# A change to a kernel

A Trainium2 kernel in raw Bass. Each change is traced through the code before it is run; then its result is given, and at the end why.

## The inputs

From the reference program:

~~~python
D_MODEL = 1024
BATCH = 1
SEQ = 512
DEPTH = 1
N_META = 16
FOURIER_GROUPS = 4
FOURIER_GROUP_DIM = 128
FOURIER_WIDTH = FOURIER_GROUPS * FOURIER_GROUP_DIM
CONV_HEADS = 8
CONV_HEAD_DIM = 64
CONV_WIDTH = CONV_HEADS * CONV_HEAD_DIM
CONV_TAPS = 3
N_BRANCHES = 2
D_FF = 2816
RMS_EPS = 1e-6
IN_COLS = FOURIER_WIDTH + 3 * CONV_WIDTH + N_BRANCHES * D_MODEL
DILATED_PATTERNS = ((128, 1), (512, 4), (2048, 16))
N_GROUPS = len(DILATED_PATTERNS)
HEADS_PER_GROUP = 4
N_HEADS_A = N_GROUPS * HEADS_PER_GROUP
HEAD_DIM = 128
QKV_WIDTH = N_HEADS_A * HEAD_DIM
ATTN_OUT = HEADS_PER_GROUP * HEAD_DIM
CONV_DIM = D_MODEL
CONV_WIDTH_2 = 31
FFN_CONV_WIDTH = 3
N_BUCKETS = 32
MAX_DISTANCE = 2048
IN_WIDTH = 3 * QKV_WIDTH + 2 * CONV_DIM + 2 * D_MODEL
LN_EPS = 1e-5
NEG_INF = -1e30
_drawn_inputs = setup_inputs
def setup_inputs(seed=0):
    out = dict(first_inputs(seed))
    for name, value in second_inputs(seed + 1).items():
        if name != "x":
            out[name + "_2"] = value
    return out
def setup_inputs(seed=0):
    import zlib
    import numpy as np
    out = dict(_drawn_inputs(seed))
    spreads = {}
    factors = {'b_gates': 8.0,
     'conv_b_mix': 7.19,
     'g_mix_post': 3.018,
     'g_ffn_pre': 2.872,
     'conv_b_ffn': 5.981,
     'g_ffn_post': 14.79,
     'b_gate_2': 38.48,
     'conv_ln_b_2': 55.926,
     'ffn_conv_b_2': 23.197,
     'rel_bias_2': 3.258,
     'conv_dw_b_2': 31.187,
     'conv_ln_g_2': 23.206,
     'norm_mix_pre_2': 4.672,
     'norm_mix_post_2': 17.342,
     'norm_ffn_pre_2': 4.257,
     'norm_ffn_post_2': 19.8}
    for name, (base, spread) in spreads.items():
        noise = np.random.default_rng([zlib.crc32(name.encode()), seed]).standard_normal(out[name].shape)
        drawn = base * np.exp(spread * noise) if base else spread * noise
        out[name] = __import__('jax').numpy.asarray(drawn.astype(out[name].dtype))
    for name, factor in factors.items():
        out[name] = (out[name] * factor).astype(out[name].dtype)
    return out
~~~

## The kernel

This version passes the check below. Parts that the changes do not touch are left out, as marked.

~~~python
from contextlib import ExitStack
import numpy as np
import concourse.bass as bass
from concourse import mybir
P = 128
D = 1024
KD = D // P
SEQ = 512
N_META = 16
L1 = N_META + SEQ
CUT = 12
N1 = L1 - CUT
H1 = N1 // 2
FW = 512
KF = FW // P
# ... lines 16 to 20 left out
HEADS = 4
GROUPS = ((128, 1), (512, 4), (2048, 16))
NG = len(GROUPS)
QB = SEQ // P
# ... lines 25 to 31 left out
PIECE = KD * P
PHASES = (
    ("u", 4, 4, 0), ("c", 4, 4, 0), ("v", 4, 4, 0), ("b", 4, 4, 0), ("gates1", 16, 16, 0),
    ("branches1", 8, 16, 16), ("out1", 8, 8, 0), ("up1", 44, 44, 0), ("down1", 24, 8, 0),
    ("glu", 16, 16, 0), ("heads", 52, 52, 0),
    ("attnout", 4, 8, 8), ("pw", 8, 8, 8), ("out2", 8, 8, 0), ("up2", 44, 44, 0), ("down2", 24, 8, 0),
)
C0, T0, G0 = {}, {}, {}
_c = _t = _g = 0
for _name, _dc, _dt, _dg in PHASES:
    C0[_name], T0[_name], G0[_name] = _c, _t, _g
# ... lines 43 to 54 left out
NV = _n
READY = {}
_n = 0
for _name, _w in (("h1", 8), ("yb", 4), ("yf", 4), ("merged", 8), ("h1f", 8), ("f1", KFF), ("x2", 8), ("h2", 8),
                  ("attn", HEADS * QB), ("silu", 8), ("mixed", 8), ("h2f", 8), ("f2", KFF)):
    _n += _w
    READY[_name] = _n
SQ = {name: KD * n for n, name in enumerate(("post1", "post1f", "ln", "post2", "post2f"))}
SQP = {name: KD * n for n, name in enumerate(("pre1", "pre1f", "pre2", "pre2f"))}
NORMS = {"pre1": (L1 // 6, 6), "post1": (N1 // 6, 6), "pre1f": (N1 // 6, 6), "post1f": (P, QB), "pre2": (P, QB),
         "ln": (P, QB), "post2": (P, QB), "pre2f": (P, QB), "post2f": (P, QB)}
NTH = {name: n + 1 for n, name in enumerate(NORMS)}
SLOTS = 9 * HEADS + 16
BLOCK_AT = [9 * (n // QB + 1) + 2 * (n % QB) + 1 for n in range(HEADS * QB)]
TAPS_A_SLOT = 5
V_CONV = 6
TAPS_TO = [min(TAPS_A_SLOT * _s, TAPS * V_CONV) for _s in range(SLOTS + 1)]
CONV_AT = {-(-TAPS * (m + 1) // TAPS_A_SLOT): m for m in range(V_CONV)}
CONV_AT[22], CONV_AT[40] = V_CONV, V_CONV + 1
CONV_AT = dict(sorted(CONV_AT.items()))
CONV_NTH = {m: n for n, m in enumerate(CONV_AT.values())}
# ... lines 76 to 82 stand in the diff
SUMS = 6
def two_block_kernel(nc, x_in, w_in, vec_in, dftc_in, dftp_in, onehot_in, rel_in, out):
    F32, F32R = mybir.dt.float32, mybir.dt.float32r
    ALU = mybir.AluOpType
    ACT = mybir.ActivationFunctionType
    AX = mybir.AxisListType
    ds = bass.ds
    with ExitStack() as ctx:
        def sem(name):
            return ctx.enter_context(nc.semaphore(name))
        at = [(nc.sbuf_base + 63) // 64 * 64]
        def put(name, shape, dt=F32, offset=None):
            size = int(np.prod(shape[1:])) * 4
            if offset is None:
                offset = at[0]
                at[0] += (size + 31) // 32 * 32
            assert offset + size <= nc.sbuf_usable_end, (name, offset + size)
            return nc.alloc_sbuf_tensor_at(name, list(shape), dt, offset=offset)
        raw = put("raw", [P, 2, PIECE])
        whi = put("whi", [P, 2, PIECE], F32R)
        wlo = put("wlo", [P, 2, PIECE], F32R)
# ... lines 104 to 107 left out
        vecs = put("vecs", [P, NV])
# ... lines 109 to 122 left out
        gates1 = put("gates1", [P, 16, N1], offset=big)
        o = big + 16 * N1 * 4
        b_g = put("b_g", [P, KF, N1], offset=o)
        o += KF * N1 * 4
        cin1 = put("cin1", [P, KF, N1 + 2], offset=o)
        o += KF * (N1 + 2) * 4
# ... lines 129 to 138 left out
        o = ut_at + 2 * KD * N1 * 4
        ybh = put("ybh", [P, KF, N1], F32R, offset=o)
        ybl = put("ybl", [P, KF, N1], F32R, offset=o + KF * N1 * 4)
        yfh = put("yfh", [P, KF, N1], F32R, offset=x_at)
        yfl = put("yfl", [P, KF, N1], F32R, offset=x_at + KF * N1 * 4)
        mgh = put("mgh", [P, KD, N1], F32R, offset=ut_at)
        mgl = put("mgl", [P, KD, N1], F32R, offset=ut_at + KD * N1 * 4)
        mix1 = put("mix1", [P, KD, N1], offset=big)
# ... lines 147 to 171 left out
        x2h = put("x2h", [P, KD, SEQ], F32R, offset=o - 2 * HEADS * SEQ * 4)
        x2l = put("x2l", [P, KD, SEQ], F32R, offset=o)
        qkv[0] = put("qkv0", [P, 9, SEQ], offset=o)
        gates2 = put("gates2", [P, 16, SEQ], offset=o)
        ps = ctx.enter_context(nc.psum_tensor("ps", [P, 8, 512], F32))
# ... lines 177 to 182 stand in the diff
        w_landed = [sem("w_landed0"), sem("w_landed1")]
        w_hi = sem("w_hi")
        w_split = sem("w_split")
        w_used = sem("w_used")
        tile_read = sem("tile_read")
        stage_free = sem("stage_free")
        operand_ready = sem("operand_ready")
# ... lines 190 to 213 left out
        dft_done = sem("dft_done")
        dft_even = sem("dft_even")
# ... lines 216 to 237 left out
        def vec(name, n):
            return vecs[:, VCOL[name] + n:VCOL[name] + n + 1] if isinstance(n, int) else vecs[:, ds(n + VCOL[name], 1)]
        def halves(t):
            return t.rearrange("p (h n) -> p h n", h=2)
        def tile_psum(pair, two):
            return ps[:, 2 * pair:2 * pair + 2, 0:H1] if two else ps[:, 2 * pair, :]
        def groups_of(i):
            first = max(i - 1, 0) * P
            w0 = (i + 1) * P - first
            n = (i + 1) * P
            return ((0, 0, first, n), (1, w0, 0, n), (2, w0 + n, 0, n))
        def key_blocks(i):
            return [(g, kb) for g, _, k0, k1 in groups_of(i) for kb in range(k0 // P, k1 // P)]
# ... lines 251 to 253 left out
                act.dma_start(
                    bias[:, (0, 256, 256 + SEQ)[g]:(256, 256 + SEQ, 256 + 2 * SEQ)[g]],
                    bass.AP(bias_copies.tensor, (g * HEADS + j) * P * BIAS_W + P - 1 + x0,
                            [[BIAS_W - 1, P], [1, SEQ - x0]])).then_inc(bias_landed, 16)
# ... lines 258 to 269 stand in the diff
                    sp.dma_start(raw[:, s, :], w_in[ds(it * 2 + s, 1)].rearrange("a p c -> (a p) c")) \
                      .then_inc(w_landed[s], 16)
            for k in range(KD):
                sp.wait_ge(res_ready, 3 * KD + k + 1)
                sp.dma_start(out[:, k, :], res[:, k, N_META:L1]).then_inc(stored, 16)
            sp.wait_ge(stored, 16 * KD)
        @block.gpsimd
        def _(pool):
# ... lines 278 to 283 left out
            pool.memset(cin1[:, :, N1 + 1:N1 + 2], 0.0).then_inc(set_up, 1)
            pool.memset(stage[:, :, N1:N1 + 2], 0.0).then_inc(set_up, 1)
# ... lines 286 to 292 left out
            def add_squares_of_res(name, width):
                for k in range(KD):
                    pool.wait_ge(sqp_ready, SQP[name] + k + 1)
                    if k == 0:
                        pool.tensor_copy(accp[:, 0:width], sq[:, 0, 0:width]).then_inc(sqp_used, 1)
                    else:
                        pool.wait_ge(sqp_used, SQP[name] + k)
                        pool.tensor_tensor(accp[:, 0:width], accp[:, 0:width], sq[:, k % 2, 0:width], ALU.add) \
                            .then_inc(sqp_used, 1)
            def taps_of(m):
                row, product, src = work[:, m % 2 + 2, 0:SEQ], tmp[:, 1, 0:SEQ], cin2[:, m, :]
# ... lines 304 to 308 left out
                with pool.Fori(1, TAPS) as t:
                    weight = vecs[:, ds(t * KD + (VCOL["conv_dw_w_2"] + m), 1)].broadcast_to([P, SEQ])
                    pool.wait_ge(pool_taps, t + t0)
                    pool.tensor_tensor(product, src[:, ds(t, SEQ)], weight, ALU.mult).then_inc(pool_products, 1)
                    pool.wait_ge(pool_products, t + (TAPS - 1) * (m - V_CONV))
                    pool.tensor_tensor(row, row, product, ALU.add).then_inc(pool_taps, 1)
# ... lines 315 to 328 left out
            add_squares_of_res("pre1f", N1)
# ... lines 330 to 335 left out
        def _(pe):
            def three_passes(pair, slot, w_at, k, operand, spans, start, stop):
                hi_part, lo_part = operand
                cols = slice(w_at * P, (w_at + 1) * P)
                for n, (w, xx) in enumerate(((whi, hi_part), (whi, lo_part), (wlo, hi_part))):
                    for h, (a, b) in enumerate(spans):
# ... lines 342 to 365 stand in the diff
                        if k == KD - 1:
                            last.then_inc(w_used, 1)
                    if k >= lag:
                        last = three_passes(1, 1, k - lag, k - lag, operand, spans, k == lag, k == KD + lag - 1)
                    if norm is not None and k == KD + 0:
                        sum_channels(norm, accp)
                    if norm is not None and k == KD + 1:
# ... lines 373 to 379 stand in the diff
            def sum_channels(name, src):
                w, blocks = NORMS[name]
                if src is accp:
                    pe.wait_ge(sqp_used, SQP[name] + KD)
# ... lines 384 to 389 left out
            def spread_inverse(name):
                w, blocks = NORMS[name]
                pe.wait_ge(inv_ready, NTH[name])
                for b in range(blocks):
                    bank, at_ = (STAT, b * w) if blocks == QB else (STAT + b // 3, b % 3 * w)
                    for part in range(2):
                        last = pe.matmul(ps[:, bank, at_:at_ + w], inv[0:w, part, b:b + 1].broadcast_to([w, P]),
                                         ident_r[0:w, 0:w], start=(part == 0), stop=(part == 1))
                last.then_inc(spread_ready, 1)
            def half_piece_tiles(phase, piece, slot, tile, pair, operand, spans):
                pe.wait_ge(w_split, piece + (C0[phase] + 1))
                for a in range(2):
                    pe.wait_ge(tile_read, tile + (T0[phase] + a - 3))
                    last = product(pair + a, slot, 4 * a, 4, 0, operand, spans, True, True)
                last.then_inc(w_used, 1)
            def ffn(up, dn, operand, spans, h_name, f_name, norm):
                one_piece_tiles(up, 2 * KFF, operand, spans, READY[h_name] - KD, norm)
                with pe.Fori(0, KD // 2) as it:
                    for m in range(2):
                        for c in range(3):
                            n = it * 6 + (3 * m + c)
                            slot = (3 * m + c) % 2
                            pe.wait_ge(w_split, n + (C0[dn] + 1))
                            if c == 0:
                                pe.wait_ge(tile_read, it * 2 + (T0[dn] + m - 1))
                            if m == 0:
                                pe.wait_ge(operand_ready, READY[f_name] - KFF + min(KD * (c + 1), KFF))
                            product(m, slot, 0, min(KD, KFF - KD * c), KD * c, (fh, fl), [(0, SEQ)],
                                    c == 0, c == 2).then_inc(w_used, 1)
            all1 = [(0, L1 // 2), (L1 // 2, L1)]
            cut1 = [(CUT, CUT + H1), (CUT + H1, L1)]
            row1 = [(0, H1), (H1, N1)]
# ... lines 422 to 428 left out
            first_two_tiles("u", (xh, xl), all1, 0, "pre1")
            for n in range(2, KF):
                one_piece_tile("u", n, n % 2, (xh, xl), all1)
# ... lines 432 to 435 left out
            for phase, n in (("c", 2), ("v", 2), ("b", 2), ("gates1", 8)):
                with pe.Fori(0, n) as it:
                    for s in range(2):
                        one_piece_tile(phase, it * 2 + s, s, (xh, xl), cut1)
# ... lines 440 to 443 left out
            pe.wait_ge(tile_read, T0["branches1"])
            pe.wait_ge(operand_ready, READY["yb"])
# ... lines 446 to 457 left out
            for g in range(KF):
# ... lines 459 to 461 left out
                if g >= 2:
                    pe.wait_ge(operand_ready, READY["yb"] + g - 1)
                for part in range(2):
                    for r in range(RT):
                        last = pe.matmul(ps[:, 2 * (g % 2) + part, 0:HALF1],
# ... lines 467 to 476 stand in the diff
            ffn("up1", "down1", (xh, xl), cut1, "h1f", "f1", "pre1f")
            sum_channels("post1f", acc)
            spread_inverse("post1f")
            one_piece_tiles("glu", 16, (x2h, x2l), row2, READY["x2"] - KD, "pre2")
            pe.wait_ge(operand_ready, READY["h2"])
# ... lines 482 to 489 left out
            def scores(n):
# ... lines 491 to 494 left out
                for g, at_, k0, k1 in groups_of(i):
                    last = pe.matmul(ps[:, 4 + g, 0:k1 - k0], qkv[j % 2][:, 3 + g, i * P:(i + 1) * P],
                                     qkv[j % 2][:, 6 + g, k0:k1], start=True, stop=True)
# ... lines 498 to 504 left out
            def weigh_values(n):
# ... lines 506 to 508 left out
                if n:
                    pe.wait_ge(operand_ready, READY["h2"] + n)
# ... lines 511 to 515 left out
            def mid_tile(n):
                if n - 1 in BLOCK_AT:
                    turn_probs(BLOCK_AT.index(n - 1))
                if n == MEAN_AT + 2:
                    sum_channels("ln", acc)
                if n == MEAN_AT + 3:
                    spread_inverse("ln")
            for n in range(SLOTS):
                if n - 2 in BLOCK_AT:
                    weigh_values(BLOCK_AT.index(n - 2))
                if n in BLOCK_AT:
                    scores(BLOCK_AT.index(n))
                if n < 9 * HEADS and n % 9 in (3, 4, 5):
                    turn_values(n // 9, n % 9 - 3)
                if n == MEAN_AT:
# ... lines 531 to 533 left out
                one_piece_tile("heads", n, n % 2, (xh, xl), row2, middle=lambda: mid_tile(n))
            pe.wait_ge(tile_read, T0["attnout"])
            pe.wait_ge(rstd_ready, 4)
            with pe.Fori(0, 2) as it:
                for s in range(2):
                    half_piece_tiles("attnout", it * 2 + s, s, it * 4 + 2 * s, 2 * s, (ath, atl), row2)
            one_piece_tiles("pw", KD, (sh, sl), row2, READY["silu"] - KD)
            one_piece_tiles("out2", KD, (xh, xl), row2, READY["mixed"] - KD)
# ... lines 542 to 547 left out
        def _(act):
            def w_to_hi(nth, slot):
                act.wait_ge(w_landed[slot], nth * 16 + 16)
                act.activation(whi[:, slot, :], raw[:, slot, :], ACT.Copy).then_inc(w_hi, 1)
            def piece_used(phase, n):
                act.wait_ge(w_used, n + (C0[phase] + 1))
# ... lines 554 to 569 left out
                                   ACT.Copy).then_inc(rstd_ready, 1)
            def cut_residual(name, gain, a, b, dst, landed=None):
                for k in range(KD):
                    if landed is not None:
                        act.wait_ge(landed[k], 16)
# ... lines 575 to 580 stand in the diff
                root(name)
                keep_rstd(name)
            def staged(phase, n, slot, src, dst, func=ACT.Identity):
                act.wait_ge(stage_free, n + (G0[phase] + 1))
                act.activation(dst, src, func).then_inc(tile_read, 1)
            def ffn(up, dn, last_phase):
                act.preload_act_table(ACT.Gelu_apprx_tanh)
                with act.Fori(0, KFF) as it:
                    for s in range(2):
                        piece_used(up, it * 2 + s)
                        w_to_hi(it + (C0[up] // 2 + 1), s)
# ... lines 592 to 594 left out
                def down_body(it, more):
                    for m in range(2):
                        for c in range(3):
                            n = it * 6 + (3 * m + c)
                            piece_used(dn, n)
                            if c == 2:
                                t = it * 2 + m
                                dst = down[:, t, :] if isinstance(t, int) else \
                                    down[:, ds(t, 1), :].rearrange("p a n -> p (a n)")
                                square(t + SQ["post1f" if dn == "down1" else "post2f"], tile_psum(m, False),
                                       sq[:, m, 0:SEQ])
                                act.activation(dst, tile_psum(m, False), ACT.Identity,
                                               scale=vec("g_ffn_post" if dn == "down1" else "norm_ffn_post_2", t)) \
                                   .then_inc(tile_read, 1)
                            if more or 3 * m + c < 4:
                                w_to_hi(it * 3 + (C0[dn] // 2 + (3 * m + c) // 2 + 1), (3 * m + c) % 2)
# ... lines 611 to 619 left out
                p0 = 4 + 2 * (g % 2)
                act.activation(bias_rows[:, g, :].rearrange("p (h n) -> p h n", h=2),
                               ps[0:NG * HEADS, p0:p0 + 2, 0:BIAS_W // 2], ACT.Copy).then_inc(bias_copied, 1)
            def hi_parts(phase, turns):
                with act.Fori(0, turns) as it:
# ... lines 625 to 635 stand in the diff
            hi_parts("c", 2)
            bias_row(2)
            hi_parts("v", 2)
            hi_parts("b", 2)
            act.preload_act_table(ACT.Sigmoid)
            with act.Fori(0, 8) as it:
                for s in range(2):
                    piece_used("gates1", it * 2 + s)
                    w_to_hi(it + (C0["gates1"] // 2 + 1), s)
                    act.wait_ge(tile_read, it * 2 + (T0["gates1"] + s + 1))
                    dst = gates1[:, ds(it * 2 + s, 1), :].rearrange("p a n -> p (a n)")
                    act.activation(dst, stage[:, s, 0:N1], ACT.Sigmoid, bias=vec("b_gates", it * 2 + s)) \
# ... lines 648 to 658 left out
                    rows_out(g + 1)
                act.wait_ge(dft_done, g + 1)
                act.activation(tmp[:, g % 2, 0:HALF1], ps[:, 2 * (g % 2), 0:HALF1], ACT.Copy).then_inc(dft_even, 1)
            act.wait_ge(gate_used, 18)
            with act.Fori(0, 4) as it:
# ... lines 664 to 670 stand in the diff
                for s in range(2):
                    piece_used("out1", it * 2 + s)
                    square(it * 2 + (SQ["post1"] + s), tile_psum(s, True), halves(sq[:, s, 0:N1]))
                    dst = mix1[:, ds(it * 2 + s, 1), :].rearrange("p a (h n) -> p (a h) n", h=2)
                    act.activation(dst, tile_psum(s, True), ACT.Identity, scale=vec("g_mix_post", it * 2 + s)) \
                       .then_inc(tile_read, 1)
                    w_to_hi(it + (C0["out1"] // 2 + 1), s)
# ... lines 678 to 685 left out
            with act.Fori(0, KD) as it:
                piece_used("glu", it * 2)
                w_to_hi(it + (C0["glu"] // 2 + 1), 0)
                act.wait_ge(h_ready, it + 1)
                act.activation(xh[:, ds(it, 1), 0:SEQ].rearrange("p a n -> p (a n)"), tmp[:, 0, 0:SEQ], ACT.Copy) \
                   .then_inc(h_hi, 1)
                piece_used("glu", it * 2 + 1)
                w_to_hi(it + (C0["glu"] // 2 + 1), 1)
# ... lines 694 to 702 left out
            def exp(n):
                width = P * len(key_blocks(n % QB))
                act.wait_ge(max_ready, n + 1)
                act.activation(probs[:, 0:width], probs[:, 0:width], ACT.Exp, bias=small[:, 0:1],
                               accum_out=small[:, 1:2]).then_inc(exp_ready, 1)
            def turned_probs(n):
                width = P * len(key_blocks(n % QB))
                act.wait_ge(probs_turned, n + 1)
                act.activation(pt[:, 0:width], ps[:, 4:7, :].rearrange("p b n -> p (b n)")[:, 0:width],
# ... lines 712 to 720 left out
            for n in range(SLOTS):
# ... lines 722 to 728 left out
                if MEAN_AT <= n < MEAN_AT + 2:
                    for m in range(4 * (n - MEAN_AT), 4 * (n - MEAN_AT) + 4):
                        act.wait_ge(centred, m + 1)
                        square(SQ["ln"] + m, cin2[:, m, 0:SEQ], sq[:, m % 2, 0:SEQ])
                if n == MEAN_AT + 3:
                    root("ln", 3)
                if n == MEAN_AT + 4:
                    keep_rstd("ln")
                if LN_AT < n <= LN_AT + 2:
                    for m in range(4 * (n - LN_AT - 1), 4 * (n - LN_AT)):
# ... lines 739 to 767 left out
                    staged("pw", it * 2 + s, s, tile_psum(s, False), stage[:, s, 2:2 + SEQ])
# ... lines 769 to 782 left out
        def _(dve):
# ... lines 784 to 796 left out
            def w_to_lo(phase, n, slot):
                dve.wait_ge(w_hi, n + (C0[phase] + 3))
                dve.tensor_tensor(wlo[:, slot, :], raw[:, slot, :], whi[:, slot, :].bitcast(F32),
                                  ALU.subtract).then_inc(w_split, 1)
# ... lines 801 to 808 left out
            def inverse(name):
# ... lines 810 to 815 left out
                dve.tensor_tensor(inv[0:w, 1, 0:blocks], roots[0:w, 1, 0:blocks], inv[0:w, 0, 0:blocks].bitcast(F32),
                                  ALU.subtract).then_inc(inv_ready, 1)
            def cut_lo(name, k, gain, a, b, hi_part, lo_part):
                dve.wait_ge(x_hi, SQP[name] + k + 1)
                dve.scalar_tensor_tensor(out=lo_part(k), in0=res[:, k, a:b], scalar=vec(gain, k),
                                         in1=hi_part(k).bitcast(F32), op0=ALU.mult, op1=ALU.subtract) \
                   .then_inc(operand_ready, 1)
            def to_residual(name, src, a, b, r0, cut=None):
                width = b - a
                inverse(name)
                dve.wait_ge(spread_ready, NTH[name])
                for k in range(KD):
# ... lines 828 to 832 left out
                    else:
                        step(dve.tensor_tensor(halves(row), halves(src(k)), ps[:, STAT:STAT + 2, 0:width // 2],
# ... lines 835 to 837 left out
                    if cut is not None and k:
                        cut(k - 1)
                if cut is not None:
                    cut(KD - 1)
            def scaled(phase, n, slot, dst):
                dve.wait_ge(w_used, n + (C0[phase] + 1))
                dve.tensor_tensor(dst, tile_psum(slot, False), rstd[:, 0:SEQ], ALU.mult).then_inc(tile_read, 1)
            def scaled1(phase, n, slot, dst, by):
                dve.wait_ge(w_used, n + (C0[phase] + 1))
                dve.tensor_tensor(halves(dst), tile_psum(slot, True), halves(by), ALU.mult).then_inc(tile_read, 1)
            def two_taps_more(dst, src, at_, width, w, tile, tiles, last):
                step(dve.scalar_tensor_tensor(out=dst, in0=src(at_, width), scalar=vec(w, tile), in1=dst,
                                              op0=ALU.mult, op1=ALU.add))
                after_step()
                last(dve.scalar_tensor_tensor(out=dst, in0=src(at_ + 2, width), scalar=vec(w, tile + 2 * tiles),
                                              in1=dst, op0=ALU.mult, op1=ALU.add))
            def ffn(up, dn, off, w, b, name, f_name):
                def for_gelu(instruction):
                    instruction.then_inc(a_ready, 1)
                def pair(it):
                    dve.wait_ge(operand_ready, it + (READY[f_name] - KFF))
                    for s in range(2):
                        if up == "up1":
                            scaled1(up, it * 2 + s, s, stage[:, s, 0:N1], rstd[:, 0:N1])
# ... lines 862 to 866 left out
                        step(dve.tensor_scalar(row, stage[:, s, off + 1:off + 1 + SEQ],
# ... lines 868 to 870 left out
                        two_taps_more(row, lambda a, n: stage[:, s, a:a + n], off, SEQ, w, it + s * KFF, 2 * KFF,
# ... lines 872 to 876 left out
                    f_hi = fh[:, ds(it, 1), :].rearrange("p a n -> p (a n)")
                    f_lo = fl[:, ds(it, 1), :].rearrange("p a n -> p (a n)")
                    step(dve.tensor_copy(f_hi, work[:, 3, 0:SEQ]))
                    after_step()
                    dve.tensor_tensor(f_lo, work[:, 3, 0:SEQ], f_hi.bitcast(F32), ALU.subtract) \
                       .then_inc(operand_ready, 1)
                loop(KFF, 7, pair)
# ... lines 884 to 897 left out
            def only_weights(phase, turns):
                def body(it):
                    for s in range(2):
                        w_to_lo(phase, it * 2 + s, s)
# ... lines 902 to 915 stand in the diff
            kept = rstd[:, CUT:L1]
            step(dve.tensor_tensor(acc[:, 0:N1], kept, kept, ALU.mult))
            for n in range(KF):
                dve.wait_ge(w_used, n + 1)
# ... lines 920 to 926 left out
                step(dve.tensor_tensor(folded[:, 1, n, 1:HALF1], ahead, behind, ALU.subtract))
                step(dve.tensor_copy(folded[:, 0, n, 0:HALF1 + 1:HALF1], ut[:, n, 0:HALF1 + 1:HALF1]))
            after_step()
            def value(phase, it):
                for s in range(2):
                    dst = b_g[:, ds(it * 2 + s, 1), :] if phase == "b" else cin1[:, ds(it * 2 + s, 1), 1:N1 + 1]
                    scaled1(phase, it * 2 + s, s, dst.rearrange("p a n -> p (a n)"),
                            kept if phase == "b" else acc[:, 0:N1])
                    w_to_lo(phase, it * 2 + s, s)
            def conv_in(it):
                for s in range(2):
                    dve.wait_ge(tile_read, T0["v"])
                    row = cin1[:, ds(it * 2 + s, 1), 1:N1 + 1].rearrange("p a n -> p (a n)")
# ... lines 940 to 944 left out
            dve.wait_ge(tile_read, T0["gates1"])
            def gate(it, s):
                dve.wait_ge(gate_used, it * 4 + (s + 1))
                scaled1("gates1", it * 4 + s, s % 2, stage[:, s % 2, 0:N1], kept)
                w_to_lo("gates1", it * 4 + s, s % 2)
            def short_conv(it):
                src = cin1[:, ds(it, 1), :].rearrange("p a n -> p (a n)")
                gate(it, 0)
                step(dve.tensor_scalar(work[:, 1, 0:N1], src[:, 1:N1 + 1], vec("conv_w_mix", it + KF),
                                       vec("conv_b_mix", it), ALU.mult, ALU.add))
                after_step()
                two_taps_more(work[:, 1, 0:N1], lambda a, n: src[:, a:a + n], 0, N1, "conv_w_mix", it, KF, step)
                gate(it, 1)
                after_step()
                dve.wait_ge(operand_ready, it + READY["h1"])
                step(dve.tensor_tensor(work[:, 2, 0:N1], work[:, 1, 0:N1],
                                       b_g[:, ds(it, 1), :].rearrange("p a n -> p (a n)"), ALU.mult))
                gate(it, 2)
                after_step()
                y_hi = ybh[:, ds(it, 1), :].rearrange("p a n -> p (a n)")
                y_lo = ybl[:, ds(it, 1), :].rearrange("p a n -> p (a n)")
                step(dve.tensor_copy(y_hi, work[:, 2, 0:N1]))
                after_step()
                dve.tensor_tensor(y_lo, work[:, 2, 0:N1], y_hi.bitcast(F32), ALU.subtract) \
                   .then_inc(operand_ready, 1)
                gate(it, 3)
            loop(4, 5, short_conv)
            for g in range(KF):
                dve.wait_ge(dft_even, g + 1)
                even, odd, row = tmp[:, g % 2, 0:HALF1], ps[:, 2 * (g % 2) + 1, 0:HALF1], work[:, 1 + g % 2, 0:N1]
                dve.wait_ge(operand_ready, READY["yb"] + max(g - 1, 0))
                step(dve.tensor_tensor(row[:, 0:HALF1 - CUT + 1], even[:, CUT - 1:HALF1], odd[:, CUT - 1:HALF1],
                                       ALU.add))
                step(dve.tensor_tensor(row[:, HALF1 - CUT + 1:N1][:, ::-1], even[:, 0:HALF1 - 1],
                                       odd[:, 0:HALF1 - 1], ALU.subtract))
                after_step()
                step(dve.tensor_copy(yfh[:, g, :], row))
# ... lines 982 to 992 stand in the diff
                dve.wait_ge(operand_ready, n + (READY[name] - KD))
                step(dve.tensor_tensor(work[:, 2, 0:width], work[:, 1, 0:width], first, ALU.add))
                after_step()
                step(dve.tensor_copy(hi_part, work[:, 2, 0:width]))
                after_step()
                dve.tensor_tensor(lo_part, work[:, 2, 0:width], hi_part.bitcast(F32), ALU.subtract) \
                   .then_inc(operand_ready, 1)
            def first_branch(phase, at_, n, slot, gates, width, off):
                dve.wait_ge(tile_read, at_ + (T0[phase] + 1))
                gate = gates[:, ds(n, 1), :].rearrange("p a n -> p (a n)")
                dve.tensor_tensor(gate, gate, stage[:, slot, off:off + width], ALU.mult).then_inc(stage_free, 1)
# ... lines 1004 to 1014 stand in the diff
            def squares_with(phase, name, width):
                start_sum(width)
                def body(it):
                    for s in range(2):
                        add_squares(it * 2 + (SQ[name] + s), width, s)
                        w_to_lo(phase, it * 2 + s, s)
                loop(KD // 2, 0, body)
            squares_with("out1", "post1", N1)
# ... lines 1023 to 1035 left out
            def glu(it):
                row = cin2[:, ds(it, 1), TAPS - 1:TAPS - 1 + SEQ].rearrange("p a n -> p (a n)")
                scaled("glu", it * 2, 0, row)
                w_to_lo("glu", it * 2, 0)
                dve.wait_ge(operand_ready, it + READY["x2"])
                dve.scalar_tensor_tensor(out=tmp[:, 0, 0:SEQ],
                                         in0=res[:, ds(it, 1), N_META:L1].rearrange("p a n -> p (a n)"),
# ... lines 1043 to 1045 left out
                dve.tensor_tensor(xl[:, ds(it, 1), 0:SEQ].rearrange("p a n -> p (a n)"), tmp[:, 0, 0:SEQ],
                                  xh[:, ds(it, 1), 0:SEQ].rearrange("p a n -> p (a n)").bitcast(F32), ALU.subtract) \
                   .then_inc(operand_ready, 1)
# ... lines 1049 to 1071 left out
            def biased_scores(n):
# ... lines 1073 to 1076 left out
                for g, at_, k0, k1 in groups_of(i):
                    b0 = (256 - (k1 - k0), 256 + x0, 256 + SEQ + x0)[g]
                    step(dve.scalar_tensor_tensor(out=probs[:, at_:at_ + k1 - k0], in0=ps[:, 4 + g, 0:k1 - k0],
                                                  scalar=SCALE, in1=bias[:, b0:b0 + k1 - k0],
                                                  op0=ALU.mult, op1=ALU.add))
                    width = at_ + k1 - k0
# ... lines 1083 to 1086 left out
            def normalised(n):
                width = P * len(key_blocks(n % QB))
# ... lines 1089 to 1091 left out
                dve.tensor_scalar(probs[:, 0:width], probs[:, 0:width], small[:, 5:6], None, ALU.mult) \
                   .then_inc(probs_ready, 1)
            def attention_lo(n):
                j, i = n // QB, n % QB
                dve.wait_ge(attn_hi, n + 1)
                dve.tensor_tensor(atl[:, j, i * P:(i + 1) * P], ps[:, 7, 0:P],
                                  ath[:, j, i * P:(i + 1) * P].bitcast(F32), ALU.subtract) \
                   .then_inc(operand_ready, 1)
            def centre(m):
                dve.tensor_tensor(cin2[:, m, 0:SEQ], cin2[:, m, 0:SEQ], tmp[:, 0, 0:SEQ], ALU.subtract) \
# ... lines 1102 to 1106 left out
            def silu_parts(m):
# ... lines 1108 to 1110 left out
                dve.tensor_tensor(sl[:, m, :], cin2[:, m, 0:SEQ], sh[:, m, :].bitcast(F32), ALU.subtract) \
                   .then_inc(operand_ready, 1)
# ... lines 1113 to 1117 left out
            for n in range(SLOTS):
                t = TAPS_TO[n]
                if n in BLOCK_AT:
# ... lines 1121 to 1123 left out
                    normalised(BLOCK_AT.index(n))
                before_lo = TAPS_TO[n + 1] if n + 1 in BLOCK_AT else (TAPS_TO[n] + TAPS_TO[n + 1]) // 2
# ... lines 1126 to 1128 left out
                if n - 1 in BLOCK_AT:
                    attention_lo(BLOCK_AT.index(n - 1))
                if n + 1 in BLOCK_AT:
                    biased_scores(BLOCK_AT.index(n + 1))
# ... lines 1133 to 1143 left out
                if n == MEAN_AT - 1:
# ... lines 1145 to 1147 left out
                if MEAN_AT - 1 <= n < MEAN_AT + 1:
                    for m in range(4 * (n - MEAN_AT + 1), 4 * (n - MEAN_AT + 1) + 4):
                        centre(m)
                if n == MEAN_AT + 2:
                    inverse("ln")
                if n == LN_AT:
                    dve.wait_ge(rstd_ready, 4)
# ... lines 1155 to 1162 stand in the diff
                    w_to_lo("attnout", it * 2 + s, s)
                    for a in range(2):
                        n = it * 4 + (2 * s + a)
                        first_branch("attnout", n, n, a, gates2, SEQ, 2)
            loop(2, 0, branch2)
            def merge2(it):
# ... lines 1169 to 1175 stand in the diff
            squares_with("out2", "post2", SEQ)
            to_residual("post2", lambda k: mix2[:, k, :], N_META, L1, 2 * KD,
                        lambda k: cut_lo("pre2f", k, "norm_ffn_pre_2", N_META, L1, lambda k: xh[:, k, 0:SEQ],
                                         lambda k: xl[:, k, 0:SEQ]))
            inverse("pre2f")
# ... lines 1181 to 1183 left out
def _weight_tiles(w, first=0, count=None):
    k, m = w.shape
    t = w.reshape(k // P, P, m // P, P).transpose(2, 1, 0, 3)
    return t[first:first + (count or m // P)]
def _whole(w, first=0, count=None):
    return _weight_tiles(w, first, count).reshape(-1, P, PIECE)
def _paired(w):
    t = _weight_tiles(w).reshape(KD // 2, 2, P, 4 * P)
    return t.transpose(0, 2, 1, 3).reshape(-1, P, PIECE)
def _long(w):
    t = _weight_tiles(w).reshape(KD, P, KFF * P)
    t = np.concatenate([t, np.zeros((KD, P, 3 * PIECE - KFF * P), t.dtype)], axis=2)
    return t.reshape(KD, P, 3, PIECE).transpose(0, 2, 1, 3).reshape(-1, P, PIECE)
def _ffn_up(w):
    t = _whole(w).reshape(2, KFF, P, PIECE)
    return t.transpose(1, 0, 2, 3).reshape(-1, P, PIECE)
def _heads(w):
    t = _whole(w, 0, 3 * NG * HEADS).reshape(3, NG * HEADS, P, PIECE)
    t = np.concatenate([t[2:], t[:2]]).reshape(3 * NG, HEADS, P, PIECE)
    return t.transpose(1, 0, 2, 3).reshape(-1, P, PIECE)
def _glu(w):
    n = 3 * NG * HEADS
    t = _whole(w, n, 2 * KD).reshape(2, KD, P, PIECE)
    return t.transpose(1, 0, 2, 3).reshape(-1, P, PIECE)
def _onehot():
    table = np.zeros((BUCKETS + 1, NG, BIAS_W), np.float32)
    exact = BUCKETS // 2
    for g, (window, dilation) in enumerate(GROUPS):
        for y in range(BIAS_W):
# ... lines 1213 to 1217 left out
            if d >= exact:
                b = exact + int(np.float32(np.log(np.float32(d / exact))) / np.float32(np.log(MAX_DISTANCE / exact))
                                * np.float32(BUCKETS - exact))
# ... lines 1221 to 1223 left out
def _dft():
    c = np.arange(P)
    angle = 2 * np.pi * ((c[:, None] * c[None, :]) % P) / P
    chans = np.concatenate([np.cos(angle), np.sin(angle)], axis=1).astype(np.float32)
    t = np.arange(RT * ROWS)
    angle = 2 * np.pi * ((t[:, None] * np.arange(1, HALF1 + 1)[None, :]) % L1) / L1
    rows = np.stack([np.cos(angle), -np.sin(angle)]) / np.sqrt(float(L1 * P))
    rows[:, HALF1 + 1:] = 0.0
    rows = rows.reshape(2, RT, ROWS, HALF1).transpose(2, 1, 0, 3)
    return chans, np.ascontiguousarray(rows).astype(np.float32)
def kernel(**inputs):
    import concourse.bacc as _bacc
    from concourse.bass_utils import run_bass_kernel_spmd as _run
    a = {name: np.asarray(value) for name, value in inputs.items()}
# ... lines 1238 to 1244 stand in the diff
        _paired(a["w_attn_out_2"][0]), _whole(a["conv_pw_w_2"][0]), _whole(a["w_out_2"][0]),
        _ffn_up(a["w_up_2"][0]), _long(a["w_down_2"][0])])
    rows = np.concatenate([a["meta_tokens"], a["x"][0]], axis=0)
    chans, positions = _dft()
    arrays = {
        "x_dram": np.ascontiguousarray(rows.reshape(L1, KD, P).transpose(2, 1, 0)),
        "w_dram": stream,
        "vec_dram": np.ascontiguousarray(
            np.concatenate([a[name].reshape(-1, P) for name, _ in VECS], axis=0).T),
# ... lines 1254 to 1256 left out
        "rel_dram": np.concatenate([a["rel_bias_2"], np.full((1, NG * HEADS), NEG_INF, np.float32)], axis=0),
# ... lines 1258 to 1265 left out
    return np.ascontiguousarray(got.transpose(2, 1, 0)).reshape(1, SEQ, D)
~~~

## The check

Each version is built for the chip and then run in the instruction-level simulator with its race detector on. The run must end, and the outputs must be finite and agree with the reference within bounds. A version can fail by a data race, a semaphore race, a deadlock, NaN or inf, wrong values, a read of memory that it has not written, or a refusal by the build. The simulator fills memory that was never written with NaN and refuses most reads of bytes that still belong to an earlier tile.

## Change 1, to the kernel above

~~~diff
--- before.py
+++ after.py
@@ -76,7 +76,7 @@
 assert sorted(CONV_NTH) == list(range(KD)) and list(CONV_NTH)[-1] == KD - 1
 MEAN_AT = max(CONV_AT) + 3
 LN_AT = MEAN_AT + 4
-assert LN_AT + 2 < SLOTS and MEAN_AT + 2 > BLOCK_AT[-1] + 1
+assert LN_AT + 4 < SLOTS and MEAN_AT + 2 > BLOCK_AT[-1] + 1
 MEAN_BANK = 1
 BIAS_W = 640
 STAT = 4
@@ -177,6 +177,7 @@
         bias_dram = nc.dram_tensor("bias_rows_dram", [NG * HEADS, BIAS_W], F32, kind="Internal").ap()
         bias_copies = nc.dram_tensor("bias_copies_dram", [NG * HEADS, P, BIAS_W], F32, kind="Internal").ap()
         x_landed = [sem(f"x_landed{k}") for k in range(KD)]
+        gain_landed = sem("gain_landed")
         vec_landed = sem("vec_landed")
         onehot_landed = sem("onehot_landed")
         dft_landed = sem("dft_landed")
@@ -258,12 +259,12 @@
         block = ctx.enter_context(nc.Block())
         @block.sync
         def _(sp):
-            sp.dma_start(vecs[:, :], vec_in).then_inc(vec_landed, 16)
-            sp.dma_start(raw[:, 0, :], w_in[0]).then_inc(w_landed[0], 16)
+            sp.dma_start(vecs[:, 0:KD], vec_in[:, 0:KD]).then_inc(gain_landed, 16)
             for k in range(KD):
                 sp.dma_start(res[:, k, :], x_in[:, k, :]).then_inc(x_landed[k], 16)
-                if k == 0:
-                    sp.dma_start(raw[:, 1, :], w_in[1]).then_inc(w_landed[1], 16)
+                if k < 2:
+                    sp.dma_start(raw[:, k, :], w_in[k]).then_inc(w_landed[k], 16)
+            sp.dma_start(vecs[:, KD:], vec_in[:, KD:]).then_inc(vec_landed, 16)
             with sp.Fori(1, CHUNKS // 2) as it:
                 for s in range(2):
                     sp.wait_ge(w_split, it * 2 + (s - 1))
@@ -342,24 +343,26 @@
                         last = pe.matmul(ps[:, 2 * pair + h, 0:b - a], w[:, slot, cols], xx[:, k, a:b],
                                          start=start and n == 0, stop=stop and n == 2)
                 return last
-            def product(pair, slot, w_at, kts, k0, operand, spans, start, stop, middle=None):
+            def product(pair, slot, w_at, kts, k0, operand, spans, start, stop, middle=None, ready=None):
                 for k in range(kts):
+                    if ready is not None:
+                        pe.wait_ge(operand_ready, ready + k + 1)
                     if middle is not None and k == kts // 2:
                         middle()
                     last = three_passes(pair, slot, w_at + k, k0 + k, operand, spans, start and k == 0,
                                         stop and k == kts - 1)
                 return last
-            def one_piece_tile(phase, n, slot, operand, spans, middle=None):
+            def one_piece_tile(phase, n, slot, operand, spans, middle=None, ready=None):
                 pe.wait_ge(w_split, n + (C0[phase] + 1))
                 pe.wait_ge(tile_read, n + (T0[phase] - 1))
-                product(slot, slot, 0, KD, 0, operand, spans, True, True, middle).then_inc(w_used, 1)
+                product(slot, slot, 0, KD, 0, operand, spans, True, True, middle, ready).then_inc(w_used, 1)
             def first_two_tiles(phase, operand, spans, ready, norm=None):
                 lag = 3
-                for p in range(2):
-                    pe.wait_ge(w_split, C0[phase] + p + 1)
                 if T0[phase]:
                     pe.wait_ge(tile_read, T0[phase])
                 for k in range(KD + lag):
+                    if k in (0, lag):
+                        pe.wait_ge(w_split, C0[phase] + (k > 0) + 1)
                     if k < KD:
                         pe.wait_ge(operand_ready, ready + k + 1)
                         last = three_passes(0, 0, k, k, operand, spans, k == 0, k == KD - 1)
@@ -373,7 +376,11 @@
                         spread_inverse(norm)
                 last.then_inc(w_used, 1)
             def one_piece_tiles(phase, tiles, operand, spans, ready, norm=None):
-                first_two_tiles(phase, operand, spans, ready, norm)
+                if norm is not None:
+                    first_two_tiles(phase, operand, spans, ready, norm)
+                else:
+                    one_piece_tile(phase, 0, 0, operand, spans, ready=ready)
+                    one_piece_tile(phase, 1, 1, operand, spans)
                 with pe.Fori(1, tiles // 2) as it:
                     for s in range(2):
                         one_piece_tile(phase, it * 2 + s, s, operand, spans)
@@ -467,10 +474,10 @@
                                          pa[0:ROWS, g % 2, r, part * P:(part + 1) * P],
                                          dftp[0:ROWS, r, part, :], start=(r == 0), stop=(r == RT - 1))
                 last.then_inc(dft_done, 1)
-            pe.wait_ge(operand_ready, READY["yf"])
             with pe.Fori(0, 4) as it:
-                half_piece_tiles("branches1", it * 2, 0, it * 4, 0, (yfh, yfl), row1)
-                half_piece_tiles("branches1", it * 2 + 1, 1, it * 4 + 2, 2, (ybh, ybl), row1)
+                half_piece_tiles("branches1", it * 2, 0, it * 4, 2, (ybh, ybl), row1)
+                pe.wait_ge(operand_ready, READY["yf"])
+                half_piece_tiles("branches1", it * 2 + 1, 1, it * 4 + 2, 0, (yfh, yfl), row1)
             one_piece_tiles("out1", KD, (mgh, mgl), row1, READY["merged"] - KD)
             sum_channels("post1", acc)
             spread_inverse("post1")
@@ -575,6 +582,8 @@
                     else:
                         act.wait_ge(res_ready, SQP[name] - KD + k + 1)
                     act.activation(dst(k), res[:, k, a:b], ACT.Identity, scale=vec(gain, k)).then_inc(x_hi, 1)
+                    if landed is not None and k < 2:
+                        w_to_hi(0, k)
                     if k >= 2:
                         act.wait_ge(sqp_used, SQP[name] + k - 1)
                     act.activation(sq[:, k % 2, 0:b - a], res[:, k, a:b], ACT.Square).then_inc(sqp_ready, 1)
@@ -625,11 +634,10 @@
                     for s in range(2):
                         piece_used(phase, it * 2 + s)
                         w_to_hi(it + (C0[phase] // 2 + 1), s)
-            act.wait_ge(vec_landed, 16)
-            for s in range(2):
-                w_to_hi(0, s)
+            act.wait_ge(gain_landed, 16)
             act.wait_ge(set_up, 10)
             cut_residual("pre1", "g_mix_pre", 0, L1, lambda k: xh[:, k, :], x_landed)
+            act.wait_ge(vec_landed, 16)
             hi_parts("u", 2)
             bias_row(0)
             bias_row(1)
@@ -664,7 +672,7 @@
                 for s in range(2):
                     piece_used("branches1", it * 2 + s)
                     for a in range(2):
-                        staged("branches1", it * 4 + (2 * s + a), a, tile_psum(2 * s + a, True),
+                        staged("branches1", it * 4 + (2 * s + a), a, tile_psum(2 - 2 * s + a, True),
                                halves(stage[:, a, 0:N1]))
                     w_to_hi(it + (C0["branches1"] // 2 + 1), s)
             with act.Fori(0, 4) as it:
@@ -902,14 +910,15 @@
                 loop(turns, 0, body)
             for n, free in enumerate((stage_free, stage_free, sq_used, sq_used, gate_used, gate_used)):
                 dve.memset(small[:, 6 + n:7 + n], 0.0).then_inc(free, 1)
-            dve.wait_ge(vec_landed, 16)
-            for s in range(2):
-                dve.wait_ge(w_hi, s + 1)
-                dve.tensor_tensor(wlo[:, s, :], raw[:, s, :], whi[:, s, :].bitcast(F32), ALU.subtract) \
-                   .then_inc(w_split, 1)
+            dve.wait_ge(gain_landed, 16)
             for k in range(KD):
                 dve.wait_ge(x_landed[k], 16)
                 cut_lo("pre1", k, "g_mix_pre", 0, L1, lambda k: xh[:, k, :], lambda k: xl[:, k, :])
+                if k < 2:
+                    dve.wait_ge(w_hi, k + 1)
+                    dve.tensor_tensor(wlo[:, k, :], raw[:, k, :], whi[:, k, :].bitcast(F32), ALU.subtract) \
+                       .then_inc(w_split, 1)
+            dve.wait_ge(vec_landed, 16)
             inverse("pre1")
             dve.wait_ge(set_up, 10)
             dve.wait_ge(rstd_ready, 1)
@@ -982,11 +991,11 @@
                 after_step()
                 dve.tensor_tensor(yfl[:, g, :], row, yfh[:, g, :].bitcast(F32), ALU.subtract) \
                    .then_inc(operand_ready, 1)
-            def merge(phase, name, at_, n, slot, gates, width, off, hi_part, lo_part):
+            def merge(phase, name, at_, n, slot, gates, first_at, width, off, hi_part, lo_part):
                 dve.wait_ge(tile_read, at_ + (T0[phase] + 1))
                 dve.wait_ge(stage_free, at_ + (G0[phase] + 2))
-                first = gates[:, ds(n, 1), :].rearrange("p a n -> p (a n)")
-                gate = gates[:, ds(n + KD, 1), :].rearrange("p a n -> p (a n)")
+                first = gates[:, ds(n + first_at, 1), :].rearrange("p a n -> p (a n)")
+                gate = gates[:, ds(n + (KD - first_at), 1), :].rearrange("p a n -> p (a n)")
                 dve.tensor_tensor(work[:, 1, 0:width], gate, stage[:, slot, off:off + width], ALU.mult) \
                    .then_inc(stage_free, 1)
                 dve.wait_ge(stage_free, at_ + (G0[phase] + 3))
@@ -1004,11 +1013,11 @@
             def branches1(it):
                 w_to_lo("branches1", it * 2, 0)
                 for a in range(2):
-                    first_branch("branches1", it * 4 + a, it * 2 + a, a, gates1, N1, 0)
+                    first_branch("branches1", it * 4 + a, it * 2 + (KD + a), a, gates1, N1, 0)
                 w_to_lo("branches1", it * 2 + 1, 1)
                 for a in range(2):
                     n = it * 2 + a
-                    merge("branches1", "merged", it * 4 + (2 + a), n, a, gates1, N1, 0,
+                    merge("branches1", "merged", it * 4 + (2 + a), n, a, gates1, KD, N1, 0,
                           mgh[:, ds(n, 1), :].rearrange("p a n -> p (a n)"),
                           mgl[:, ds(n, 1), :].rearrange("p a n -> p (a n)"))
             loop(4, 4, branches1)
@@ -1155,8 +1164,8 @@
                 if LN_AT <= n < LN_AT + 2:
                     for m in range(4 * (n - LN_AT), 4 * (n - LN_AT) + 4):
                         layer_norm(m)
-                if LN_AT < n <= LN_AT + 2:
-                    for m in range(4 * (n - LN_AT - 1), 4 * (n - LN_AT)):
+                if LN_AT < n <= LN_AT + 4:
+                    for m in range(2 * (n - LN_AT - 1), 2 * (n - LN_AT)):
                         silu_parts(m)
             def branch2(it):
                 for s in range(2):
@@ -1169,7 +1178,7 @@
                 for s in range(2):
                     n = it * 2 + s
                     w_to_lo("pw", n, s)
-                    merge("pw", "mixed", n, n, s, gates2, SEQ, 2,
+                    merge("pw", "mixed", n, n, s, gates2, 0, SEQ, 2,
                           xh[:, ds(n, 1), 0:SEQ].rearrange("p a n -> p (a n)"),
                           xl[:, ds(n, 1), 0:SEQ].rearrange("p a n -> p (a n)"))
             loop(4, 4, merge2)
@@ -1238,7 +1247,7 @@
     w1, w2 = a["w_in"][0], a["w_in_2"][0]
     stream = np.concatenate([
         _whole(w1, 0, 4), _whole(w1, 4, 4), _whole(w1, 12, 4), _whole(w1, 8, 4), _whole(w1, 16, 16),
-        np.stack([_paired(a["w_fourier"][0]), _paired(a["w_conv_out"][0])], axis=1).reshape(-1, P, PIECE),
+        np.stack([_paired(a["w_conv_out"][0]), _paired(a["w_fourier"][0])], axis=1).reshape(-1, P, PIECE),
         _whole(a["w_out"][0]),
         _ffn_up(a["w_up"][0]), _long(a["w_down"][0]),
         _glu(w2), _heads(w2), _whole(w2, 52, 16),
~~~

### Trace

1. The hunks in order.
 - The `LN_AT` assert becomes `LN_AT + 4 < SLOTS`.
 - `gain_landed` is a new semaphore.
 - SP loads `vecs[:, 0:KD]`, interleaves `w_in[0]` and `w_in[1]` with x, and loads `vecs[:, KD:]` last.
 - PE: `product` and `one_piece_tile` gain `ready`; `first_two_tiles` splits its `w_split` wait; `one_piece_tiles` without a norm runs tile 0, then tile 1.
 - PE `branches1`: conv (`ybh`) first on pairs 2, 3, then fourier (`yfh`) on pairs 0, 1, with the `yf` wait inside the loop.
 - ACT: `w_to_hi(0, k)` moves into `cut_residual`; waits become `gain_landed`, then `vec_landed`; `staged` reads pair `2 - 2 * s + a`.
 - DVE: the first two `wlo` writes move among the `cut_lo` calls; `merge` gains `first_at`; the branch gates swap; `silu_parts` runs two per slot.
 - Host: the `np.stack` order is swapped.

2. Slot constants. With 31 taps and 5 per slot, the `CONV_AT` keys are 7, 13, 19, 25, 31, 38, plus 22 and 40. So `MEAN_AT` = 43 and `LN_AT` = 47. `SLOTS` = 52, and 51 < 52 holds. Slots 48 to 51 do m = 0,1 / 2,3 / 4,5 / 6,7, so all eight run and the last is in the last slot. Layer norm does m 0..3 in slot 47 and 4..7 in slot 48, ahead of each use. Could ACT stall on the later DVE parts? `sh[:, m, :]`, `sl[:, m, :]` and `cin2[:, m, 0:SEQ]` are indexed by m with no two-deep reuse. ACT's silu lines are left out, and nothing printed makes them wait for `operand_ready`. The count stays in order: attention's 16 increments precede silu's 8 on DVE.

3. Start, vectors. `vecs[:, 0:KD]` has 8 columns, the size of `g_mix_pre` (1024 / 128). Is it the first vector? The `VECS` and `VCOL` lines are left out, so this stays unseen; the width fits exactly. Until `vec_landed`, ACT and DVE read only `vec("g_mix_pre", k)` in `cut_residual` and `cut_lo`. ACT waits for `vec_landed` before `hi_parts("u", 2)` and DVE before `inverse("pre1")`, so every later vector is covered on those engines. Separate semaphores count the two DMAs, so no intermediate count is confused (the Trainium skill's DMA page asks for a separate semaphore per transfer in flight).

4. Start, weights. SP issues gain, x0, w0, x1, w1, x2 to x7, rest. ACT trip k = 0: wait x_landed[0], write `xh`, then `w_to_hi(0, 0)` waits `w_landed[0]` 16 and raises `w_hi` to 1. Trip k = 1 raises it to 2. From k = 2, `sqp_used` ≥ 1 comes from Pool, which has square 0 already. DVE after `cut_lo` k = 0 waits `w_hi` 1 and writes `wlo[:, 0]`; k = 1 waits 2. ACT never waits for DVE here, so there is no cycle. SP's loop at it = 1, s = 0 waits `w_split` ≥ 1, so raw slot 0 is refilled only after DVE's read, which itself follows ACT's.

5. `first_two_tiles`: at k = 0 it waits `C0 + 1`; at k = 3, `C0 + 2`. Slot 1 is first used by `three_passes(1, 1, k - lag, ...)` at k = 3, after that wait. Slot 0 is used from k = 0. Covered.

6. `one_piece_tiles` without norm serves out1, pw and out2. The old wait was `tile_read` ≥ T0; tile 0 now waits T0 - 1. Is pair 0 free then?
 - out1: branches1 now ends with tile 14 on pair 0 and tile 15 on pair 1. T0 - 1 means tiles through 14 have been read. Tile 1 on pair 1 waits T0.
 - pw: attnout ends with tiles 6, 7 on pairs 2, 3; pairs 0, 1 were tiles 4, 5.
 - out2: pw tile 6 was pair 0, tile 7 pair 1.
 For branches1 and pw, ACT's `staged` alone raises `tile_read`, in order, so the count identifies the tile. The operand waits run over `ready + 1` to `ready + 8` in tile 0, before tile 1 reads the operand.

7. branches1 on PE, it = 0. Piece 0: tiles 0, 1, pairs 2, 3, banks 4 to 7. Piece 1: tiles 2, 3, pairs 0, 1. At it = 1, tile 4 waits `tile_read` ≥ T0 + 1, so tile 0, the last user of pair 2, has been read; tile 5 waits T0 + 2. At it = 3, tile 14 waits T0 + 11, covering tile 10 on pair 0. ACT maps s = 0 to pairs 2, 3 and s = 1 to 0, 1, matching.

8. The conv tiles now start while the transform results are still being read. Those lie in `ps[:, 2 * (g % 2) + part, ...]`, banks 0 to 3; the conv tiles use banks 4 to 7. Could something else still be read in 4 to 7? `bias_row` uses 4 to 7, but ACT's copies precede the `w_hi` increments behind later `w_split` waits. The row transform's banks are in left-out lines; its result `pa` must be evacuated before the dft matmuls, which precede conv on PE. `tile_read` ≥ `T0["branches1"]` covers the gates.

 Pairs 0, 1: `operand_ready` ≥ `READY["yf"]` = 16 follows DVE's fourth `yfl` write, hence its reads of odd banks, and `dft_even` 4, hence ACT's reads of even banks. No same-bank overlap remains. `ybh` is complete by `READY["yb"]`, waited for earlier.

9. `stage` is now filled before DVE finishes the transform. Does anything still use it? `act.wait_ge(gate_used, 18)` covers the sixteen sigmoid reads plus two initial counts. DVE's transform loop uses `tmp`, `ps`, `work`, `yfh` and `yfl`, not `stage`. ACT's tiles 0, 1 need `stage_free` 1 and 2, given by the memsets; tiles 2, 3 need 3 and 4, from `first_branch`. DVE first waits `w_hi` for `w_to_lo(..., it * 2, 0)`, which ACT raises after tiles 0, 1. No cycle.

10. Values. Even pieces now hold `w_conv_out`, multiplied by `ybh`; odd ones `w_fourier`, by `yfh`. Gates: `first_branch` uses index `it * 2 + (KD + a)`, 8 to 15, the former conv gates. `merge` with `first_at` = KD reads first at n + 8 and gate at n + 0. The last trip has n = 7: 15 and 7, within 16. pw passes 0, giving first n and gate n + 8 as before. The added product is the same sum in the other order. In `merge`, at_ = 2 waits `stage_free` 4, then 5 after its own increment, as the sequence gives.

11. `loop(4, 4, branches1)` still has two merges of two steps, so step counts hold. New operands are slices and the same matmul shapes, legal as before.

12. Forecast: no fault follows from the printed code. The riskiest access is the conv matmul into banks 4 to 7 and the refill of banks 0 to 3 afterwards, closed by `pe.wait_ge(operand_ready, READY["yf"])` and ACT's `gate_used` wait. The main residual doubts are the unseen vector order and the unseen row-transform banks. The version should pass.

Verdict before the run: it passes the check (chance of passing: 87 in 100).

### Result

The version passed the check.

## Why change 1 passed

A near version failed with a data race:

~~~text
PsumBankConflict: PSUM bank conflict (core 0): PE WRITE(ps) and the earlier Activation READ(ps) both use PSUM bank 2, partitions 0-31, and nothing orders them: the earlier instruction is Activation instruction #79 and engine PE is only synchronized with Activation instructions through #78.
Prior Instruction I-4765 : ACT Activation wait:S[dft_done]>=4 out=[dt.float32@tmp_62_set+528:[[1056, 128], [1, 264]]] in=[dt.float32@ps_set+1024:[[4096, 128], [1, 264]], 0, 1, 0] func=ActivationFunctionType.Copy  update:S[dft_even]++1
[cut]
~~~

From that version to this one:

~~~diff
--- before.py
+++ after.py
@@ -475,9 +475,8 @@
                                          dftp[0:ROWS, r, part, :], start=(r == 0), stop=(r == RT - 1))
                 last.then_inc(dft_done, 1)
-            pe.wait_ge(operand_ready, READY["yf"] - 1)
             with pe.Fori(0, 4) as it:
-                half_piece_tiles("branches1", it * 2, 0, it * 4, 0, (ybh, ybl), row1)
+                half_piece_tiles("branches1", it * 2, 0, it * 4, 2, (ybh, ybl), row1)
                 pe.wait_ge(operand_ready, READY["yf"])
-                half_piece_tiles("branches1", it * 2 + 1, 1, it * 4 + 2, 2, (yfh, yfl), row1)
+                half_piece_tiles("branches1", it * 2 + 1, 1, it * 4 + 2, 0, (yfh, yfl), row1)
             one_piece_tiles("out1", KD, (mgh, mgl), row1, READY["merged"] - KD)
             sum_channels("post1", acc)
@@ -674,5 +673,5 @@
                     piece_used("branches1", it * 2 + s)
                     for a in range(2):
-                        staged("branches1", it * 4 + (2 * s + a), a, tile_psum(2 * s + a, True),
+                        staged("branches1", it * 4 + (2 * s + a), a, tile_psum(2 - 2 * s + a, True),
                                halves(stage[:, a, 0:N1]))
                     w_to_hi(it + (C0["branches1"] // 2 + 1), s)
~~~

The weak spot is the start of `branches1`, where the conv tiles run while the transform's last results are still being read.

In the near version PE waited for `READY["yf"] - 1` = 15. That count covers the transform through g = 2 only. It then ran `half_piece_tiles("branches1", it * 2, 0, it * 4, 0, (ybh, ybl), row1)` on pairs 0 and 1, banks 0 to 3.

At g = 3, ACT still copies `ps[:, 2 * (g % 2), 0:HALF1]`, bank 2. The message shows this read: I-4765, waiting for `dft_done` >= 4, input at `ps_set+1024`, which is bank 2 at 512 words a bank. The PE write is likely tile 1 on pair 1; its instruction is cut.

Here the conv tiles take pair argument 2, so banks 4 to 7. The fourier tiles reach banks 0 to 3 only after `pe.wait_ge(operand_ready, READY["yf"])`, 16. DVE's fourth `yfl` write follows `dve.wait_ge(dft_even, g + 1)` at 4, hence also ACT's read. ACT's `2 - 2 * s + a` follows the swap.

The rule is in the message and the skill's PSUM page: TensorE and ScalarE must not meet in one bank and quadrant. A collision of the near version on a chip is not run.

The trace in hindsight. The forecast was right. Step 8 decided it: conv in banks 4 to 7, fourier after 16, which implies `dft_even` 4.

Step 12 is false in part: "closed by `pe.wait_ge(operand_ready, READY["yf"])` and ACT's `gate_used` wait". `gate_used` 18 protects `stage`; it holds back neither the first conv tiles nor the first refill of banks 0 to 3. The bank split covers conv, and the wait for 16 covers the refill.

The other numbers recount correctly: `MEAN_AT` 43, `LN_AT` 47, 52 slots, `tile_read` T0 + 1 for tile 4 and T0 + 11 for tile 14, `stage_free` 4 and 5.

Step 3's first vector and step 8's row-transform banks rested on left-out lines. The pass settles both for the simulator.

To carry over. When matmul tiles are moved ahead of the end of an earlier stage, list the PSUM banks that the stage's last trips, all those not yet waited for, still have to read on other engines, and check that the early tiles use other banks or wait for a count that includes those trips.
